# Two-layer latent/context backbone with convolution, gated feed-forward and bidirectional retention

A Trainium2 kernel in raw Bass, and a series of changes to it. Each change is traced through the code, then its result is given.

The kernel keeps the token matrix `X` in SBUF and runs a modulated convolution block, a gated feed-forward block, four retention heads, a second feed-forward block and a final norm. SP streams weight blocks into a four-slot ring `w_raw`; ScalarE copies each block to `w_hi`, VectorE subtracts to get `w_lo`, and PE multiplies the high and low parts into PSUM. PSUM slot `p` is banks 3p to 3p+2, while banks 6 and 7 serve the `ada` modulation products and transposes, whose weights Pool loads. Each engine runs its own instruction stream, and counting semaphores such as `hi_ready`, `lo_ready`, `unit_done`, `slot_read` and `h_lo_ready` order producers, consumers and the reuse of slots.

## The inputs

The reference program's inputs, by name, type and shape:

~~~text
x: float32 [1, 512, 1024]
c: float32 [1, 1024]
ctx: float32 [1, 256, 1024]
c_ctx: float32 [1024]
ada_w: float32 [2, 1024, 6144]
ada_b: float32 [2, 6144]
norm1_g: float32 [2, 1024]
norm2_g: float32 [2, 1024]
conv_pw1_w: float32 [1, 1024, 2048]
conv_pw1_b: float32 [1, 2048]
conv_dw_w: float32 [1, 31, 1024]
conv_dw_b: float32 [1, 1024]
conv_ln_g: float32 [1, 1024]
conv_ln_b: float32 [1, 1024]
conv_pw2_w: float32 [1, 1024, 1024]
conv_pw2_b: float32 [1, 1024]
ret_w_in: float32 [1, 1024, 5120]
ret_w_out: float32 [1, 1024, 1024]
ret_decay_f: float32 [1, 4]
ret_decay_b: float32 [1, 4]
ret_gn_f: float32 [1, 1024]
ret_gn_b: float32 [1, 1024]
ffn_w_in: float32 [2, 1024, 5632]
ffn_dw_w: float32 [2, 3, 2816]
ffn_dw_b: float32 [2, 2816]
ffn_w_out: float32 [2, 2816, 1024]
final_g: float32 [1024]
~~~

## The kernel

This version passes the check below. Parts that the changes do not touch are left out, as marked.

~~~python
from contextlib import ExitStack
import concourse.bass as bass
from concourse import mybir
F32 = mybir.dt.float32
F32R = mybir.dt.float32r
ALU = mybir.AluOpType
ACT = mybir.ActivationFunctionType
ds = bass.ds
P = 128
D = 1024
KT = D // P
LAT, CTX = 512, 256
TOK = LAT + CTX
LT, CT = LAT // P, CTX // P
PART = CTX
DEPTH = 2
F = ((8 * D // 3 + 127) // 128) * 128
FT = F // P
TAPS = 31
PAD = TAPS // 2
CTX_PAD = PAD + LAT + PAD
PADW = CTX_PAD + CTX + PAD
CTX_OUT = LAT + PAD
OUTW = CTX_OUT + CTX
HEADS, DH = 4, 256
GRID_W = 64
ROWS = LAT // GRID_W
NORM_EPS, GN_EPS = 1e-6, 1e-5
CHUNKS = [FT - 16, 8, 8]
RING = 4
PW1, PW2 = 0, KT
FFN0 = PW2 + KT // 2
FFN_BLOCKS = FT + 4 * len(CHUNKS)
RET = FFN0 + FFN_BLOCKS
RET_OUT = RET + 5 * HEADS
FFN1 = RET_OUT + KT // 2
BLOCKS = FFN1 + FFN_BLOCKS
UNITS = 2 * BLOCKS
NORM_PARTS = [3, 3, 3, 3, 2, 2]
PARTS_BEFORE = [sum(NORM_PARTS[:n]) for n in range(7)]
FULL = KT // 2
def tail_uses(parts):
    return FULL + (KT - FULL) * parts
S_XT = 0
S_PW1 = S_XT + 12
S_LN = S_PW1 + 2 * KT
S_PW2 = S_LN + 2
S_FFN0 = S_PW2 + 3 * KT
S_FFN = FT + KT * (len(CHUNKS) - 1)
S_RET = S_FFN0 + S_FFN + tail_uses(3)
HEAD_USES = 8
S_RET_OUT = S_RET + HEAD_USES * HEADS
S_FFN1 = S_RET_OUT + tail_uses(2)
S_OUT = S_FFN1 + S_FFN + tail_uses(2)
X_FFN0 = 3 * KT
X_RET_OUT = X_FFN0 + 2 * KT + tail_uses(3)
X_FFN1 = X_RET_OUT + tail_uses(2)
SQ_BEFORE = {2: 0, 3: 3 * KT, 4: 3 * KT + tail_uses(3), 5: 3 * KT + tail_uses(3) + tail_uses(2)}
ADDS_BEFORE = {2: 0, 3: 3 * (KT - 1), 4: 3 * (KT - 1) + tail_uses(3) - 1, 5: 3 * (KT - 1) + tail_uses(3) + tail_uses(2) - 2}
PARTS_DONE = {2: 0, 3: 2 * KT, 4: 2 * KT + 8, 5: 2 * KT + 12}
LN_TILES = [[0, 1], [2, 3], [4, 5], [6, 7]]
# ... lines 62 to 76 left out
ADA_B = 0
NORM1, NORM2 = 96, 112
PW1_B, DW_B, LN_G, LN_B, PW2_B, FFN_DW_B, FINAL_G, C_COL = 128, 144, 152, 160, 168, 176, 220, 228
DW_W = 256
FFN_DW_W = 512
GROUP = 4
PE_TAPS = 9
DVE_TAPS = TAPS - PE_TAPS
def backbone(nc, x, c, ctx_tok, c_ctx, ada_w, ada_b, norm1_g, norm2_g, pw1_w, pw1_b, dw_w, dw_b, ln_g, ln_b,
             pw2_w, pw2_b, ret_w_in, ret_w_out, decay_f, decay_b, gn_f, gn_b, ffn_w_in, ffn_dw_w, ffn_dw_b,
             ffn_w_out, final_g, eye, ages, tri_low, tri_up, rope_row, rope_col, token_cols, out):
    with ExitStack() as stack:
        def sb(name, shape, dt=F32, where=stack):
            return where.enter_context(nc.sbuf_tensor(name, shape, dt))
        def sem(name):
            return stack.enter_context(nc.semaphore(name))
        X = sb("X", [P, KT, TOK])
# ... lines 94 to 133 left out
        with ExitStack() as ph:
# ... lines 135 to 138 left out
            V = sb("V", [P, LT, DH], F32, ph)
# ... lines 140 to 165 left out
        prow = tmp[:, :, :].rearrange("p a b -> p (a b)")[:, 0:768].rearrange("p (a b) -> p a b", b=P)
        otok = conv[:, :, :].rearrange("p a b -> p (a b)")[:, 0:LT * D].rearrange("p (t d) -> p t d", t=LT)
        ps = stack.enter_context(nc.psum_tensor("ps", [P, 8, 512], F32))
        raw_ready = [sem(f"raw_ready{r}") for r in range(RING)]
        hi_ready = sem("hi_ready")
        lo_ready = sem("lo_ready")
        unit_done = sem("unit_done")
        slot_read = [sem("slot_read0"), sem("slot_read1")]
        par_rows = sem("par_rows")
        tap_rows = sem("tap_rows")
        consts_in = sem("consts_in")
        eye_in = sem("eye_in")
        ages_in = sem("ages_in")
        tokens_in = [sem("tokens_in0"), sem("tokens_in1"), sem("tokens_in2")]
        ada_first_in = [sem(f"ada_first_in{g}") for g in range(4)]
        part_done = sem("part_done")
        stat_sq = sem("stat_sq")
        stat_used = sem("stat_used")
        filled = sem("filled")
# ... lines 185 to 242 left out
        LATS, CTXS = slice(0, LAT), slice(LAT, TOK)
        def part(t):
            return slice(t * PART, (t + 1) * PART)
        def groups(both):
            return [(0, LATS), (1, CTXS)] if both else [(0, LATS)]
# ... lines 248 to 257 left out
        def taps_at(layer):
            return 4 * FT * layer
# ... lines 260 to 263 left out
        def _(sp):
            for n, (lo, rows, src) in enumerate([
# ... lines 266 to 273 left out
                    (FFN_DW_B, 44, ffn_dw_b.rearrange("l (t p) -> (l t) p", p=P)),
                    (FINAL_G, 8, final_g.rearrange("(t p) -> t p", p=P)),
                    (C_COL, 8, c.rearrange("b (t p) -> (b t) p", p=P)),
                    (C_COL + 8, 8, c_ctx.rearrange("(t p) -> t p", p=P)),
                    (DW_W, 128, dw_w[0].rearrange("k (t p) -> (k t) p", p=P)[0:128]),
                    (DW_W + 128, 120, dw_w[0].rearrange("k (t p) -> (k t) p", p=P)[128:248]),
                    (FFN_DW_W, 66, ffn_dw_w[0].rearrange("k (t p) -> (k t) p", p=P)),
                    (FFN_DW_W + 128, 66, ffn_dw_w[1].rearrange("k (t p) -> (k t) p", p=P))]):
                r0 = lo % P
                sp.dma_start(prow[r0:r0 + rows, lo // P, :], src).then_inc(par_rows if n < 12 else tap_rows, 16)
                if n == 0:
                    sp.dma_start(ident[:], eye).then_inc(eye_in, 16)
            for dst, src in ((rrow[:], rope_row), (rcol[:], rope_col), (tcol[:], token_cols),
                             (decay_log[:, 0:HEADS], decay_f.to_broadcast([P, HEADS])),
                             (decay_log[:, HEADS:], decay_b.to_broadcast([P, HEADS]))):
                sp.dma_start(dst, src).then_inc(consts_in, 16)
            def load(unit, r, src):
                if not (isinstance(unit, int) and unit < RING):
                    sp.wait_ge(lo_ready, unit - (RING - 1))
                k = src.shape[0] // P
                sp.dma_start(w_raw[:, r, 0:k * P].rearrange("p (k n) -> p k n", n=P),
# ... lines 295 to 309 left out
            def load_ffn(first, layer):
                w_in, w_out = ffn_w_in[layer], ffn_w_out[layer]
                f = 0
                for n in CHUNKS:
# ... lines 314 to 316 left out
                    f += n
            sp.wait_ge(ada_done, 4)
            load_pairs(PW1, pw1_w[0], D, KT)
            load_cols(PW2, pw2_w[0], KT // 2)
# ... lines 321 to 328 left out
            for t in range(2):
                for jj in range(KT // 2):
                    n = 4 * t + jj
                    sp.wait_ge(slot_read[n % 2], (S_OUT + n) // 2 + 1)
                    cols = slice(2 * jj * P, 2 * (jj + 1) * P)
                    sp.dma_start(out[0].rearrange("(t p) d -> p t d", p=P)[:, 2 * t:2 * t + 2, cols],
                                 otok[:, 2 * t:2 * t + 2, cols]).then_inc(stored, 16)
            sp.wait_ge(stored, 16 * KT)
        @block.gpsimd
        def _(pool):
            nc.gpsimd.memset(mean_of[:], 1.0 / D).then_inc(filled, 1)
            nc.gpsimd.memset(eps[:, 0:1], NORM_EPS).then_inc(filled, 1)
            nc.gpsimd.memset(eps[:, 1:2], GN_EPS).then_inc(filled, 1)
            nc.gpsimd.memset(silu_c[:], 0.0).then_inc(filled, 1)
            def load_group(layer, col, done):
                for half in range(2):
                    pool.wait_ge(ada_done, done + half)
                    rows = slice(half * D // 2, (half + 1) * D // 2)
                    pool.dma_start(ada[:, half], ada_w[layer][rows, ds(col, GROUP * P)]
                                   .rearrange("(k p) n -> p k n", p=P)).then_inc(ada_in[half], 16)
            for m in range(4):
                for half in range(2):
                    if m == 3:
                        pool.wait_ge(ada_done, half + 1)
                    if m == 0 and half:
                        pool.wait_ge(par_rows, 16 * 12)
                    rows = slice(half * D // 2, (half + 1) * D // 2)
                    pool.dma_start(ada_first[m][:, half], ada_w[0][rows, m * GROUP * P:(m + 1) * GROUP * P]
                                   .rearrange("(k p) n -> p k n", p=P)).then_inc(ada_first_in[m], 16)
            with pool.Fori(0, KT) as i:
                load_group(0, i * (GROUP * P) + 4 * GROUP * P, 4 * i + 7)
                load_group(1, i * (GROUP * P), 4 * i + 9)
            with pool.Fori(0, 4) as i:
                load_group(1, i * (GROUP * P) + KT * GROUP * P, 2 * i + 39)
            for h in range(HEADS):
                if h == 0:
                    pool.wait_ge(h_lo_ready, KT * PARTS_BEFORE[4])
                    for dst, src in ((iota, ages), (tlow, tri_low), (tup, tri_up)):
                        pool.dma_start(dst[:], src).then_inc(ages_in, 16)
                else:
                    pool.wait_ge(y_step, 3 * h)
                for n, g in enumerate((gn_f, gn_b)):
                    pool.dma_start(gn_row[:, n, :], g[:, h * DH:(h + 1) * DH].to_broadcast([P, DH])) \
                        .then_inc(gn_in, 16)
        @block.tensor
        def _(pe):
            def mm(o, a, b, first, last):
                return nc.tensor.matmul(o, a, b, start=first, stop=last, skip_group_check=True)
            def slot_free(s, half):
                p = s % 2
                if half is None:
                    half = s // 2
                if not (isinstance(half, int) and half < 1):
                    pe.wait_ge(slot_read[p], half)
            def unit_product(unit, r, kt, src, streams, ready=None, done=unit_done, ks=None):
# ... lines 384 to 394 left out
                return m
            def slot(p, bank):
                return ps[:, 3 * p + bank, :]
            def pair_block(blk, q, s, half, src, both, ready):
# ... lines 399 to 404 left out
            def sum_squares(norm, t):
                g = PARTS_BEFORE[norm] + t
                pe.wait_ge(ssq_ready, add_count(norm, KT - 1, t))
                pe.wait_ge(std_ready, g - 1)
                mm(stat_bank(norm, t), mean_of[:], rstd[:, part(t)], True, True).then_inc(sq_summed, 1)
            def sum_tiles(norm, t, n_at, steps, src):
                for n in range(steps):
# ... lines 412 to 446 left out
            def out_phase_norm(blk, s, kt, src, both, ready, norm, middle=None):
                full_units(2 * blk, s, FULL, kt, src, both, ready, middle)
                by_parts(2 * blk + FULL, s + FULL, kt, src, 3 if both else 2, norm)
            def ada_products(m):
                if not isinstance(m, int) or m:
                    pe.wait_ge(ada_row_ready, m)
                first = isinstance(m, int) and m < 4
                for half in range(2):
                    if first:
                        pe.wait_ge(ada_first_in[m], 32)
                    else:
                        pe.wait_ge(ada_in[half], 16 * m - 48)
                    w = ada_first[m][:, half] if first else ada[:, half]
                    for k in range(KT // 2):
                        o = mm(ps[32 * k:32 * k + 32, 6, :], silu_c[:, half * (KT // 2) + k, :], w[:, k, :],
                               half == 0, half == 1)
                    o.then_inc(ada_done, 1)
            def ada_transposes(m):
                pe.wait_ge(ada_row_ready, m + 1)
                if not isinstance(m, int) or m:
                    pe.wait_ge(mod_sum, m)
                for t in range(GROUP):
                    o = nc.tensor.transpose(ps[:, 7, t * P:(t + 1) * P], ada_row(m)[:, t * P:(t + 1) * P], ident[:])
                o.then_inc(ada_T, 1)
            def token_transposes(t):
                pe.wait_ge(tokens_in[t], 32)
                for jj in range(KT // 2):
                    s = S_XT + 4 * t + jj
                    slot_free(s, None)
                    for a in range(2):
                        for tt in range(2):
                            m = nc.tensor.transpose(slot(s % 2, 0)[:, a * PART + tt * P:a * PART + (tt + 1) * P],
                                                    xin[:, 2 * t + tt, (2 * jj + a) * P:(2 * jj + a + 1) * P], ident[:])
                    m.then_inc(xT_done, 1)
            def token_squares(t):
                sum_tiles(0, t, 4 * t, 4, lambda n: [first_squares(t, n)[:, a, :] for a in range(2)])
            pe.wait_ge(eye_in, 16)
            token_transposes(0)
            token_transposes(1)
            pe.wait_ge(par_rows, 16 * 12)
            pe.wait_ge(tap_rows, 16 * 4)
            for j, rows in enumerate((128, 116, 128, 120, 66, 66)):
                m = nc.tensor.transpose(ps[:, 6 + j // 4, (j % 4) * P:(j % 4) * P + rows], prow[0:rows, j, :],
                                        ident[0:rows, 0:rows])
            m.then_inc(par_T, 1)
            pe.wait_ge(filled, 4)
            token_squares(0)
            token_transposes(2)
            pe.wait_ge(silu_c_ready, 2)
            ada_products(0)
            token_squares(1)
            for m in range(1, 4):
                ada_products(m)
                ada_transposes(m - 1)
                if m == 1:
                    token_squares(2)
            ada_transposes(3)
            def conv_taps(b, p):
                n = b + S_PW1 // 2
                pe.wait_ge(slot_read[1], n)
                pe.wait_ge(diag_ready, b + 1)
                pe.wait_ge(u_lo_ready, b + 1)
                for k in range(PE_TAPS):
                    for a, u in ((diag_hi, u_hi), (diag_hi, u_lo), (diag_lo, u_hi)):
                        first, last = k == 0 and a is diag_hi and u is u_hi, k == PE_TAPS - 1 and a is diag_lo
                        mm(slot(1, 0), a[:, p, k, :], u[:, k:k + LAT], first, last)
                        m = mm(slot(1, 2)[:, 0:CTX], a[:, p, k, :], u[:, CTX_OUT + k:OUTW + k], first, last)
                m.then_inc(conv_done, 1)
            def pw1_body(i):
                for q in range(2):
                    b = 2 * i + q
                    pe.wait_ge(slot_read[0], b + S_PW1 // 2)
                    if isinstance(i, int) and b == 0:
                        for t in range(3):
                            if t == 2:
                                ada_products(4)
                            for h in range(2):
                                o = slot(0, 2)[:, h * CTX:(h + 1) * CTX] if t == 2 else slot(0, h)[:, part(t)]
                                unit_product(h, h, KT, (H_hi, H_lo), [(o, part(t))], (h_lo_ready, KT * t),
                                             unit_done if t == 2 else None)
                    else:
                        for h in range(2):
                            unit_product(4 * i + (2 * q + h), 2 * q + h, KT, (H_hi, H_lo),
                                         [(slot(0, h), LATS), (slot(0, 2)[:, h * CTX:(h + 1) * CTX], CTXS)])
                            if h == 0:
                                ada_products(4 * i + (2 * q + 4))
                    ada_transposes(4 * i + (2 * q + 4))
                    ada_products(4 * i + (2 * q + 5))
                    if not (isinstance(i, int) and b == 0):
                        conv_taps(2 * i + (q - 1), 1 - q)
                    ada_transposes(4 * i + (2 * q + 5))
            pw1_body(0)
            with pe.Fori(1, KT // 2) as i:
                pw1_body(i)
            ada_products(20)
            conv_taps(KT - 1, 1)
            ada_transposes(20)
            slot_free(S_LN, None)
            for j in range(KT):
                if j == KT - 1:
                    ada_products(21)
                pe.wait_ge(slot_read[1], S_PW1 // 2 + j + 1)
                mm(slot(0, 0), mean_of[:], conv[:, j, 0:LAT], j == 0, j == KT - 1)
                m = mm(slot(0, 2)[:, 0:CTX], mean_of[:], conv[:, j, CTX_OUT:OUTW], j == 0, j == KT - 1)
            m.then_inc(mu_summed, 1)
            ada_transposes(21)
            def variance(t):
                sum_tiles(1, t, 12 + KT * t, KT, lambda n: [norm_buf[n % 4][:, part(t)]])
            for t in range(3):
                variance(t)
            src = (H_hi, H_lo)
            for t in range(3):
                for i in range(4):
                    n = 4 * t + i
# ... lines 561 to 568 left out
            def ffn(blk, s, layer, both):
                norm = 2 + 2 * layer
                last = 2 if both else 1
                H = (H_hi, H_lo)
# ... lines 573 to 619 left out
            for h in range(HEADS):
# ... lines 621 to 639 left out
                if h == 0:
                    pe.wait_ge(h_lo_ready, h_at + 3 * KT)
                    token_major(blk, toks2(1)).then_inc(unit_done, 2)
                blk += 1
# ... lines 644 to 697 left out
        def _(act):
            A = nc.scalar.activation
            def split_hi(unit, r):
                if isinstance(unit, int):
                    if unit >= UNITS:
                        return
                    act.wait_ge(raw_ready[r], 16 * (unit // RING + 1))
                    if unit >= RING:
                        act.wait_ge(unit_done, unit - (RING - 1))
                A(w_hi[:, r, :], w_raw[:, r, :], ACT.Copy).then_inc(hi_ready, 1)
            def split_hi_at(base, i, off):
                unit = base + off
# ... lines 710 to 712 left out
                act.wait_ge(unit_done, 4 * i + (unit - (RING - 1)))
                A(w_hi[:, unit % RING, :], w_raw[:, unit % RING, :], ACT.Copy).then_inc(hi_ready, 1)
            def bank(p, b):
                return ps[:, 3 * p + b, :]
            def square(norm, u, w, t=None):
# ... lines 718 to 723 left out
                A((rstd if u == 0 else sq[:, u % 2])[:, cols], X[:, u, cols], ACT.Square).then_inc(sq_ready, 1)
            def root(norm, t):
                act.wait_ge(sq_summed, PARTS_BEFORE[norm] + t + 1)
                A(rstd[:, part(t)], stat_bank(norm, t), ACT.Sqrt, bias=eps[:, 0:1]).then_inc(std_ready, 1)
            def norm_hi(norm, t, tiles):
                n_at = KT * (PARTS_BEFORE[norm] + t)
                def hi(j):
                    b = norm_buf[j % 4][:, part(t)]
                    if norm == 1:
                        act.wait_ge(modulated, KT * t + j + 1)
                        A(H_hi[:, j, part(t)], b, ACT.Copy).then_inc(h_hi_ready, 1)
                    else:
                        A(H_hi[:, j, part(t)], b, ACT.Identity, bias=shift(norm, t, j)).then_inc(h_hi_ready, 1)
                for n, j in enumerate(tiles):
                    act.wait_ge(scaled, n_at + j + 1)
                    if norm != 1:
                        hi(j)
                        continue
                    b = norm_buf[j % 4][:, part(t)]
                    A(b, b, ACT.Silu, scale=par[:, LN_G + j:LN_G + j + 1], bias=par[:, LN_B + j:LN_B + j + 1]) \
                        .then_inc(modulated, 1)
                    if n:
                        hi(tiles[n - 1])
                if norm == 1 and tiles:
                    hi(tiles[-1])
            def ada_copy(m):
                act.wait_ge(ada_done, 2 * m + 2)
                if not isinstance(m, int) or m:
                    act.wait_ge(ada_T, m)
                A(ada_row(m), ps[:, 6, :], ACT.Copy).then_inc(ada_row_ready, 1)
            for t in range(LT):
                act.dma_start(xin[:, t, :], x[0, t * P:(t + 1) * P, :]).then_inc(tokens_in[t // 2], 16)
# ... lines 756 to 759 left out
            for v in range(2):
                A(silu_c[:, :, v], par[:, C_COL + 8 * v:C_COL + 8 * v + 8], ACT.Silu).then_inc(silu_c_ready, 1)
            def token_squares(t):
                for jj in range(KT // 2):
                    s = S_XT + 4 * t + jj
                    act.wait_ge(slot_read[s % 2], s // 2 + 1)
                    if jj >= 2:
                        act.wait_ge(stat_used, 3 * t + jj - 1)
                    A(first_squares(t, jj), X[:, 2 * jj:2 * jj + 2, part(t)], ACT.Square).then_inc(stat_sq, 1)
            token_squares(0)
            token_squares(1)
            root(0, 0)
            ada_copy(0)
            token_squares(2)
            root(0, 1)
            ada_copy(1)
            root(0, 2)
            ada_copy(2)
            split_hi(0, 0)
            split_hi(1, 1)
            ada_copy(3)
            for t in range(3):
                norm_hi(0, t, range(KT))
                if t == 0:
                    split_hi(2, 2)
                    A(tap_hi[:], par[:, DW_W:DW_W + PE_TAPS * KT], ACT.Copy).then_inc(taps_split, 1)
            act.wait_ge(taps_split, 2)
            act.wait_ge(h_lo_ready, 3 * KT)
            def pw1_body(i):
                for q in range(2):
                    split_hi_at(2 * PW1, i, 2 * q + 3)
                    ada_copy(4 * i + (2 * q + 4))
                    split_hi_at(2 * PW1, i, 2 * q + 4)
                    act.wait_ge(unit_done, 4 * i + (2 * q + 2))
                    b = par[:, ds(2 * i + (PW1_B + KT + q), 1)]
                    A(rstd[:, LATS], bank(0, 1), ACT.Sigmoid, bias=b)
                    A(rstd[:, CTXS], bank(0, 2)[:, CTX:], ACT.Sigmoid, bias=b).then_inc(sig_ready, 1)
                    ada_copy(4 * i + (2 * q + 5))
                    for k in range(PE_TAPS):
                        A(diag_hi[:, q, k, :], ident[:], ACT.Copy, scale=tap_hi[:, ds(2 * i + (KT * k + q), 1)].bitcast(F32))
                        a = A(diag_lo[:, q, k, :], ident[:], ACT.Copy, scale=tap_lo[:, ds(2 * i + (KT * k + q), 1)])
                    a.then_inc(diag_ready, 1)
                    act.wait_ge(slot_read[0], 2 * i + (S_PW1 // 2 + q + 1))
                    if not (isinstance(i, int) and q == 0):
                        act.wait_ge(conv_done, 2 * i + q)
                    A(u_hi[:], upad[q], ACT.Copy).then_inc(u_hi_ready, 1)
            pw1_body(0)
            with act.Fori(1, KT // 2) as i:
# ... lines 808 to 811 left out
            def center_squares(t):
                for j in range(KT):
                    if t == 0 or j < KT - 1:
                        act.wait_ge(centered, (0, 8, 15)[t] + j + 1)
                    else:
                        act.wait_ge(slot_read[t - 1], S_LN // 2 + 1)
                    if j >= 4:
                        act.wait_ge(stat_used, 9 + 7 * t + j - 3)
# ... lines 820 to 880 left out
            def out_phase_norm(blk, s, x_at, both, layer, gate_at, norm):
                for u in range(FULL):
                    p = u % 2
                    split_hi(2 * blk + u + 3, (u + 3) % RING)
                    act.wait_ge(unit_done, 2 * blk + u + 1)
                    act.wait_ge(x_updated, x_at + u - 1)
                    gated(p, both, [mod[:, layer, gate_at + u, m:m + 1] for m in range(2)])
                    act.wait_ge(x_updated, x_at + u + 1)
                    square(norm, u, TOK if both else LAT)
                split_hi(2 * blk + 7, 3)
                by_parts(2 * blk + FULL, FULL, s, x_at, FULL, 3 if both else 2, layer, gate_at, norm, PARTS_DONE[norm],
                         tail_steps(norm))
                norm_end(2 * blk, norm, 2 if both else 1)
# ... lines 894 to 902 left out
            def ffn(blk, s, layer, both, x_at):
                f = 0
                for c_no, n in enumerate(CHUNKS):
                    act.wait_ge(x_updated, x_at)
                    def pairs(i):
                        for q in range(2):
                            g_at = layer * FT + f + q
                            if not (isinstance(i, int) and q == 0):
                                split_hi_at(2 * blk, i, 2 * q + 3)
                            split_hi_at(2 * blk, i, 2 * q + 4)
                            act.wait_ge(unit_done, 4 * i + (2 * blk + 2 * q + 2))
                            w1 = par[:, ds(2 * i + (FFN_DW_W + layer * P + FT + f + q), 1)]
                            b = par[:, ds(2 * i + (FFN_DW_B + g_at), 1)]
                            a = A(tmp[:, q, LATS], bank(q, 1), ACT.Identity, scale=w1, bias=b)
                            if both:
                                a = A(tmp[:, q, CTXS], bank(q, 2)[:, CTX:], ACT.Identity, scale=w1, bias=b)
                            a.then_inc(g_first, 1)
                            w = TOK if both else LAT
                            act.wait_ge(g_taps, (8 if both else 4) * i + (taps_at(layer) + (4 if both else 2) * (f + q + 1)))
                            A(tmp[:, q, 0:w], tmp[:, q, 0:w], ACT.Silu).then_inc(g_silu, 1)
                            act.wait_ge(slot_read[q], i + (s // 2 + 1))
                            A(mid_hi[:, ds(2 * i + q, 1), 0:w], m32[:, q:q + 1, 0:w], ACT.Copy).then_inc(mid_hi_ready, 1)
                    if c_no == 0:
                        pairs(0)
                    with act.Fori(1 if c_no == 0 else 0, n // 2) as i:
                        pairs(i)
                    f += n
                    blk, s = blk + n, s + n
                    if c_no < len(CHUNKS) - 1:
                        out_phase(blk, s, x_at, both, layer, 40)
                    else:
                        out_phase_norm(blk, s, x_at, both, layer, 40, 3 + 2 * layer)
                    blk, s, x_at = blk + 4, s + KT, x_at + KT
            ffn(FFN0, S_FFN0, 0, True, X_FFN0)
            split_hi(2 * RET + 4, (2 * RET + 4) % RING)
            act.wait_ge(consts_in, 16 * 5)
            A(ngam[:], decay_log[:], ACT.Exp).then_inc(lg_step, 1)
            act.wait_ge(lg_step, 2)
            for h in range(HEADS):
                for d in range(2):
                    A(zeta[:, h, d, :], tcol[:, 2 + 2 * d:4 + 2 * d], ACT.Exp,
                      scale=lgam[:, HEADS * d + h:HEADS * d + h + 1]).then_inc(zeta_ready, 1)
            def y_parts(h):
                act.wait_ge(yT_done, h + 1)
                for f in range(2):
                    A(y_hi[:, 2 * h + f, :], ps[:, 6 + f, :], ACT.Copy).then_inc(y_hi_ready, 1)
            for h in range(HEADS):
                blk, s = RET + 5 * h, S_RET + HEAD_USES * h
                ab = slice(h, h + 1), slice(HEADS + h, HEADS + h + 1)
                u = 2 * blk
                if h:
                    split_hi(u + 3, (u + 3) % RING)
                act.wait_ge(age_ready, 2 * h + 2)
                A(decay[:, 0, :], decay[:, 0, :], ACT.Exp, scale=lgam[:, ab[0]])
                A(decay[:, 1, :], decay[:, 1, :], ACT.Exp, scale=ngam[:, ab[1]]).then_inc(decay_exp, 1)
                if h:
                    split_hi(u + 4, (u + 4) % RING)
                split_hi(u + 5, (u + 5) % RING)
                if h:
                    y_parts(h - 1)
                split_hi(u + 6, (u + 6) % RING)
                act.wait_ge(unit_done, 2 * (blk + 2) + 2)
                A(V[:].rearrange("p a b -> p (a b)"), ps[:, 0:2, :].rearrange("p a b -> p (a b)"), ACT.Copy)
                A(vctx.rearrange("p a b -> p (a b)"), ps[:, 2, :], ACT.Copy).then_inc(slot_read[0], 1)
                split_hi(u + 7, (u + 7) % RING)
                split_hi(u + 8, (u + 8) % RING)
                act.wait_ge(score_done, 7 * h + 1)
                A(state[:].rearrange("p d f v -> p (d f v)"), ps[:, 3:5, :].rearrange("p a b -> p (a b)"),
                  ACT.Copy).then_inc(slot_read[1], 1)
                act.wait_ge(score_read, LT * (h + 1))
                A(decay[:, 0, :], iota[:], ACT.Exp, scale=lgam[:, ab[0]], bias=lgam[:, ab[0]])
                A(decay[:, 1, :], iota[:], ACT.Exp, scale=ngam[:, ab[1]], bias=lgam512[:, ab[1]]).then_inc(decay_exp, 1)
                for d in range(2):
                    act.wait_ge(unit_done, 2 * (blk + 3 + d) + 2)
# ... lines 977 to 991 left out
            for n in range(8):
# ... lines 993 to 997 left out
                A(otok[:, 2 * t:2 * t + 2, 2 * jj * P:2 * (jj + 1) * P],
                  bank(p, 0).rearrange("p (t n) -> p t n", t=2), ACT.Copy).then_inc(slot_read[p], 1)
        @block.vector
        def _(dve):
            v = nc.vector
            def bank(p, b):
                return ps[:, 3 * p + b, :]
            def split_lo(unit, r):
                if isinstance(unit, int) and unit >= UNITS:
                    return
                dve.wait_ge(hi_ready, unit + 1)
                v.tensor_tensor(w_lo[:, r, :], w_raw[:, r, :], w_hi[:, r, :].bitcast(F32), ALU.subtract) \
                    .then_inc(lo_ready, 1)
            def recip(norm, t):
                g = PARTS_BEFORE[norm] + t
                dve.wait_ge(std_ready, g + 1)
                v.reciprocal(rstd[:, part(t)], rstd[:, part(t)]).then_inc(rstd_ready, 1)
                dve.wait_ge(rstd_ready, g + 1)
            def add_squares(norm, u, w, t=None):
# ... lines 1017 to 1021 left out
                v.tensor_tensor(rstd[:, cols], rstd[:, cols], sq[:, u % 2, cols], ALU.add).then_inc(ssq_ready, 1)
            def norm_scale(norm, t, tiles):
                for j in tiles:
                    b = norm_buf[j % 4][:, part(t)]
                    if j >= 4:
                        dve.wait_ge(h_lo_ready, KT * (PARTS_BEFORE[norm] + t) + j - 3)
                    if norm == 1:
                        o = v.tensor_tensor(b, conv_part(j, t), rstd[:, part(t)], ALU.mult)
# ... lines 1030 to 1033 left out
                    o.then_inc(scaled, 1)
            def norm_lo(norm, t, tiles):
                for j in tiles:
                    dve.wait_ge(h_hi_ready, KT * (PARTS_BEFORE[norm] + t) + j + 1)
                    dst, b, hi = H_lo[:, j, part(t)], norm_buf[j % 4][:, part(t)], H_hi[:, j, part(t)].bitcast(F32)
                    if norm == 1:
                        o = v.tensor_tensor(dst, b, hi, ALU.subtract)
                    else:
                        o = v.scalar_tensor_tensor(dst, b, shift(norm, t, j), hi, ALU.add, ALU.subtract)
                    o.then_inc(h_lo_ready, 1)
            def normed(norm, t):
                norm_scale(norm, t, range(3))
                for j in range(KT):
                    if j + 3 < KT:
                        norm_scale(norm, t, [j + 3])
                    norm_lo(norm, t, [j])
            def two(ap):
                return ap.unsqueeze(2).to_broadcast([P, ap.shape[1], 2])
            def ada_sum(m, layer, g):
                dve.wait_ge(ada_T, m + 1)
                v.tensor_reduce(mod[:, layer, GROUP * g:GROUP * (g + 1), :],
                                ps[:, 7, :].rearrange("p (t j c) -> p t c j", j=4, c=32)[:, :, 0:2, :],
                                mybir.AxisListType.X, ALU.add).then_inc(mod_sum, 1)
            def modulation(m, layer, t0, t1, at):
                dve.wait_ge(mod_sum, m + 1)
                v.tensor_tensor(mod[:, layer, t0:t1, :], mod[:, layer, t0:t1, :],
                                two(par[:, ADA_B + 48 * layer + t0:ADA_B + 48 * layer + t1]), ALU.add) \
                    .then_inc(mod_ready, 1)
                at += 1
                dve.wait_ge(mod_ready, at)
                for sub, (col, g) in enumerate(((8, NORM1), (32, NORM2))):
                    if t0 <= col < t1:
                        v.scalar_tensor_tensor(gain[:, layer, sub], mod[:, layer, col:col + KT, :], 1.0,
                                               two(par[:, g + KT * layer:g + KT * (layer + 1)]), ALU.add, ALU.mult) \
                            .then_inc(mod_ready, 1)
# ... lines 1069 to 1081 left out
                        .then_inc(slot_read[s % 2], 1)
            for p in range(2):
                dve.wait_ge(slot_read[p], S_PW1 // 2)
            dve.wait_ge(par_ready, 1)
            recip(0, 0)
            recip(0, 1)
            ada_sum(0, 0, 0)
            recip(0, 2)
            ada_sum(1, 0, 1)
            ada_sum(2, 0, 2)
            split_lo(0, 0)
            split_lo(1, 1)
            ada_sum(3, 0, 3)
            modulation(3, 0, 0, 16, 0)
            dve.wait_ge(mod_ready, 2)
            for t in range(3):
                normed(0, t)
                if t == 0:
                    split_lo(2, 2)
                    dve.wait_ge(taps_split, 1)
                    v.tensor_tensor(tap_lo[:], par[:, DW_W:DW_W + PE_TAPS * KT], tap_hi[:].bitcast(F32), ALU.subtract) \
                        .then_inc(taps_split, 1)
            dve.wait_ge(h_lo_ready, 3 * KT)
            for b in upad:
                for lo, hi in ((0, PAD), (PAD + LAT, CTX_PAD), (CTX_PAD + CTX, PADW)):
                    o = v.memset(b[:, lo:hi], 0.0)
            o.then_inc(padded, 1)
            def taps(b, ks):
                row = conv[:, b, 0:OUTW]
                for k in ks:
                    n = b * DVE_TAPS + k - PE_TAPS
# ... lines 1113 to 1126 left out
            for b in range(KT):
# ... lines 1128 to 1136 left out
                v.scalar_tensor_tensor(upad[b % 2][:, CTX_PAD:CTX_PAD + CTX], bank(0, 2)[:, 0:CTX], bias, rstd[:, CTXS],
                                       ALU.add, ALU.mult).then_inc(slot_read[0], 1)
                dve.wait_ge(slot_read[0], S_PW1 // 2 + b + 1)
                ada_sum(4 + 2 * b, 0, 4 + b)
                taps(b, range(PE_TAPS, PE_TAPS + 11))
                if b:
                    merge(b - 1)
                dve.wait_ge(u_hi_ready, b + 1)
                v.tensor_tensor(u_lo[:], upad[b % 2], u_hi[:].bitcast(F32), ALU.subtract).then_inc(u_lo_ready, 1)
                ada_sum(5 + 2 * b, 1, b)
                taps(b, range(PE_TAPS + 11, TAPS))
# ... lines 1148 to 1153 left out
            def center(t):
                for j in range(KT):
                    last = j == KT - 1
                    mean = bank(0, 0)[:, part(t)] if t < 2 else bank(0, 2)[:, 0:PART]
                    v.tensor_tensor(conv_part(j, t), conv_part(j, t), mean, ALU.subtract) \
                        .then_inc(slot_read[t - 1] if last and t else centered, 1)
            dve.wait_ge(mu_summed, 1)
            for t in range(3):
                center(t)
            ada_sum(21, 1, 9)
            dve.wait_ge(centered, 8)
            dve.wait_ge(slot_read[0], S_LN // 2 + 1)
            dve.wait_ge(slot_read[1], S_LN // 2 + 1)
            recip(1, 0)
            normed(1, 0)
# ... lines 1169 to 1240 left out
            def out_phase_norm(blk, s, x_at, both, norm):
                for u in range(FULL):
                    split_lo(2 * blk + u + 3, (u + 3) % RING)
                    dve.wait_ge(x_updated, x_at - KT + u + 1)
                    residual(s, x_at, 0, u, both, u)
                    if u:
                        add_squares(norm, u, TOK if both else LAT)
                split_lo(2 * blk + 7, 3)
                final = norm == 5
                by_parts(2 * blk + FULL, FULL, s, x_at, FULL, 3 if both else 2, norm,
                         (lambda t, i: None) if final else tail_before(norm), final_step if final else tail_after(norm))
                split_lo(2 * blk + 11, 3)
                if not final:
                    norm_end(norm, 2 if both else 1)
# ... lines 1255 to 1317 left out
            def rotate(p, dst, scale, n, frees=None):
                for f in range(2):
                    n_at = n + 4 * f
                    if f == 0:
                        cs = [rrow[:, a, :].unsqueeze(2).to_broadcast([P, ROWS, GRID_W]) for a in range(2)]
                    else:
                        cs = [rcol[:, a, :].unsqueeze(1).to_broadcast([P, ROWS, GRID_W]) for a in range(2)]
                    if n_at:
                        dve.wait_ge(rot_step, n_at)
                    src = bank(p, f)
                    v.scalar_tensor_tensor(grid(cosd), grid(src), scale, cs[0], ALU.mult, ALU.mult).then_inc(rot_step, 1)
                    for a in range(2):
                        to, frm = slice(64 * a, 64 * a + 64), slice(64 - 64 * a, 128 - 64 * a)
                        o = v.scalar_tensor_tensor(grid(rot, to), grid(src, frm), scale, cs[1][to], ALU.mult, ALU.mult)
                        if f == 1 and a == 1 and frees is not None:
                            o.then_inc(slot_read[p], 1)
                            dve.wait_ge(slot_read[p], frees)
                        else:
                            o.then_inc(rot_step, 1)
                            dve.wait_ge(rot_step, n_at + 2 + a)
                    v.tensor_tensor(dst[:, f, :], cosd, rot, ALU.add).then_inc(rot_step, 1)
            def y_parts(h):
                dve.wait_ge(y_hi_ready, 2 * h + 2)
                for f in range(2):
                    v.tensor_tensor(y_lo[:, 2 * h + f, :], ps[:, 6 + f, :], y_hi[:, 2 * h + f, :].bitcast(F32),
                                    ALU.subtract).then_inc(y_lo_ready, 1)
            for h in range(HEADS):
                blk, s = RET + 5 * h, S_RET + HEAD_USES * h
                u = 2 * blk
                if h:
                    split_lo(u + 3, (u + 3) % RING)
                def ages_of_keys():
                    v.tensor_scalar(decay[:, 0, :], iota[:], tcol[:, 0:1], 0.0, ALU.subtract, ALU.max).then_inc(age_ready, 1)
                    v.tensor_scalar(decay[:, 1, :], iota[:], tcol[:, 1:2], 0.0, ALU.subtract, ALU.min).then_inc(age_ready, 1)
                if h:
                    dve.wait_ge(qdec_ready, 2 * h)
                    ages_of_keys()
                split_lo(u + 4, (u + 4) % RING)
                dve.wait_ge(unit_done, 2 * blk + 2)
                if h:
                    dve.wait_ge(yT_done, h)
                if h == 0:
                    dve.wait_ge(h_lo_ready, KT * PARTS_BEFORE[4])
                rotate(0, qT, DH ** -0.5, 15 * h, s // 2 + 1)
                if h == 0:
                    dve.wait_ge(ages_in, 16 * 3)
                    ages_of_keys()
                split_lo(u + 5, (u + 5) % RING)
                if h:
                    y_parts(h - 1)
                split_lo(u + 6, (u + 6) % RING)
                dve.wait_ge(decay_exp, 2 * h + 1)
                v.tensor_tensor(decay[:, 0, 0:P], decay[:, 0, 0:P], tup[:], ALU.mult)
                v.tensor_tensor(decay[:, 1, LAT - P:LAT], decay[:, 1, LAT - P:LAT], tlow[:], ALU.mult) \
                    .then_inc(decay_ready, 1)
                dve.wait_ge(unit_done, 2 * (blk + 1) + 2)
# ... lines 1374 to 1383 left out
                for j in range(LT):
# ... lines 1385 to 1391 left out
                    v.tensor_tensor(scores[:, 1, at1:at1 + (j + 1) * P], b[:, 0:(j + 1) * P],
                                    decay[:, 1, LAT - (j + 1) * P:], ALU.mult).then_inc(score_read, 1)
                dve.wait_ge(decay_exp, 2 * h + 2)
                dve.wait_ge(rot_step, 15 * h + 15)
# ... lines 1396 to 1444 left out
_INS = ["x", "c", "ctx", "c_ctx", "ada_w", "ada_b", "norm1_g", "norm2_g", "conv_pw1_w", "conv_pw1_b", "conv_dw_w",
# ... lines 1446 to 1467 left out
def kernel(**inputs):
# ... lines 1469 to 1474 left out
    for name, a in [(n, _np.ascontiguousarray(inputs[n])) for n in _INS] + list(shape_constants().items()):
        arrays[f"in_{name}"] = a
        args.append(nc.dram_tensor(f"in_{name}", a.shape, _mybir.dt.from_np(a.dtype), kind="ExternalInput").ap())
    args.append(nc.dram_tensor("out", (1, LAT, D), _mybir.dt.float32, kind="ExternalOutput").ap())
# ... lines 1479 to 1482 left out
~~~

## The check

Each version is built for the chip and then run in the instruction-level simulator with its race detector on. The run must end, and the outputs must be finite and agree with the reference within bounds. A version can fail by a data race (a PSUM bank conflict among them), a semaphore race, a deadlock, NaN or inf, wrong values, a read of memory that it has not written, or a refusal by the build. The simulator fills memory that was never written with NaN and refuses most reads of bytes that still belong to an earlier tile.

## Change 1, to the kernel above

This one passes the check and is taken as given; some later changes start from it.

~~~diff
--- before.py
+++ after.py
@@ -495,11 +495,10 @@
             pe.wait_ge(silu_c_ready, 2)
             ada_products(0)
             token_squares(1)
+            token_squares(2)
             for m in range(1, 4):
                 ada_products(m)
                 ada_transposes(m - 1)
-                if m == 1:
-                    token_squares(2)
             ada_transposes(3)
             def conv_taps(b, p):
                 n = b + S_PW1 // 2
@@ -769,20 +768,19 @@
             token_squares(0)
             token_squares(1)
             root(0, 0)
-            ada_copy(0)
             token_squares(2)
             root(0, 1)
+            ada_copy(0)
+            root(0, 2)
             ada_copy(1)
-            root(0, 2)
-            ada_copy(2)
             split_hi(0, 0)
             split_hi(1, 1)
+            ada_copy(2)
+            split_hi(2, 2)
             ada_copy(3)
+            A(tap_hi[:], par[:, DW_W:DW_W + PE_TAPS * KT], ACT.Copy).then_inc(taps_split, 1)
             for t in range(3):
                 norm_hi(0, t, range(KT))
-                if t == 0:
-                    split_hi(2, 2)
-                    A(tap_hi[:], par[:, DW_W:DW_W + PE_TAPS * KT], ACT.Copy).then_inc(taps_split, 1)
             act.wait_ge(taps_split, 2)
             act.wait_ge(h_lo_ready, 3 * KT)
             def pw1_body(i):
@@ -1089,18 +1087,18 @@
             recip(0, 2)
             ada_sum(1, 0, 1)
             ada_sum(2, 0, 2)
+            ada_sum(3, 0, 3)
+            modulation(3, 0, 0, 16, 0)
             split_lo(0, 0)
             split_lo(1, 1)
-            ada_sum(3, 0, 3)
-            modulation(3, 0, 0, 16, 0)
+            dve.wait_ge(taps_split, 1)
+            v.tensor_tensor(tap_lo[:], par[:, DW_W:DW_W + PE_TAPS * KT], tap_hi[:].bitcast(F32), ALU.subtract) \
+                .then_inc(taps_split, 1)
             dve.wait_ge(mod_ready, 2)
             for t in range(3):
                 normed(0, t)
                 if t == 0:
                     split_lo(2, 2)
-                    dve.wait_ge(taps_split, 1)
-                    v.tensor_tensor(tap_lo[:], par[:, DW_W:DW_W + PE_TAPS * KT], tap_hi[:].bitcast(F32), ALU.subtract) \
-                        .then_inc(taps_split, 1)
             dve.wait_ge(h_lo_ready, 3 * KT)
             for b in upad:
                 for lo, hi in ((0, PAD), (PAD + LAT, CTX_PAD), (CTX_PAD + CTX, PADW)):
~~~

## Change 2, on top of change 1

~~~diff
--- before.py
+++ after.py
@@ -768,19 +768,19 @@
             token_squares(0)
             token_squares(1)
             root(0, 0)
+            ada_copy(0)
             token_squares(2)
             root(0, 1)
-            ada_copy(0)
+            ada_copy(1)
             root(0, 2)
-            ada_copy(1)
+            ada_copy(2)
             split_hi(0, 0)
             split_hi(1, 1)
-            ada_copy(2)
-            split_hi(2, 2)
             ada_copy(3)
-            A(tap_hi[:], par[:, DW_W:DW_W + PE_TAPS * KT], ACT.Copy).then_inc(taps_split, 1)
             for t in range(3):
                 norm_hi(0, t, range(KT))
+                if t == 0:
+                    split_hi(2, 2)
             act.wait_ge(taps_split, 2)
             act.wait_ge(h_lo_ready, 3 * KT)
             def pw1_body(i):
~~~

The change restores the earlier ScalarE order of `ada_copy`, `token_squares(2)` and `root`, puts `split_hi(2, 2)` back after the first `norm_hi`, and deletes the `tap_hi` copy before that loop. Two things are to be checked: whether `ada_copy(1)` ahead of `root(0, 2)` fits the tensor engine's order, and whether `tap_hi` is written and `taps_split` reaches each value waited for.

On PE, `token_squares(2)` stands before the loop, and `ada_products(1)` needs `ada_row_ready` at 1, from `ada_copy(0)`. That copy needs `ada_done` at 2, from `ada_products(0)`, which PE has already issued. `ada_copy(1)` needs `ada_done` at 4 and `ada_T` at 1, from `ada_products(1)` and `ada_transposes(0)`. Neither waits for `root(0, 2)`, so `ada_copy(1)` may precede it.

The deleted copy wrote `tap_hi` and made the first increment of `taps_split`. The second is the `tap_lo` subtraction on VectorE, which stands behind `dve.wait_ge(taps_split, 1)`. The semaphore stays at 0, and VectorE stops there, ahead of `normed(0, t)`.

No `norm_scale` then raises `scaled`, so ScalarE stops in the first `norm_hi`, waiting for `scaled` at 1; its own `act.wait_ge(taps_split, 2)` lies further on. No `norm_lo` raises `h_lo_ready`, so PE, past `ada_transposes(3)`, stops at the first product of `pw1_body(0)`. VectorE waits for an increment that ScalarE no longer contains, while ScalarE and PE wait for VectorE: a deadlock.

Verdict: it deadlocks.

Result: the version deadlocked.

~~~text
DeadlockException: Deadlock detected!
simulate(): machine quiescent with 64 timeline(s) still parked — deadlock:
  core 0 I-1090: parked on DeviceAcquire { device: Engine { engine: PE, component: WAIT_STAGE }, role: OTHER, parts: DeviceParts { mask: 65535, mode: 0 } }
  core 0 I-1090: parked on SemWait { wait: SyncWait { sync_type: semaphore, id: 150, ant_name: Some("h_lo_ready"), wait_mode: sem_ge_imm, wait_value: Some(1), wait_reg: None }, receive_overhead_ns: 29 }
  core 0 I-1091: parked on DeviceAcquire { device: Engine { engine: PE, component: WAIT_STAGE }, role: OTHER, parts: DeviceParts { mask: 65535, mode: 0 } }
  core 0 I-1092: parked on DeviceAcquire { device: Engine { engine: PE, component: WAIT_STAGE }, role: OTHER, parts: DeviceParts { mask: 65535, mode: 0 } }
[cut]
~~~

## Change 3, on top of change 1

~~~diff
--- before.py
+++ after.py
@@ -772,15 +772,15 @@
             root(0, 1)
             ada_copy(0)
             root(0, 2)
-            ada_copy(1)
+            for m in range(1, 4):
+                ada_copy(m)
             split_hi(0, 0)
             split_hi(1, 1)
-            ada_copy(2)
-            split_hi(2, 2)
-            ada_copy(3)
             A(tap_hi[:], par[:, DW_W:DW_W + PE_TAPS * KT], ACT.Copy).then_inc(taps_split, 1)
             for t in range(3):
                 norm_hi(0, t, range(KT))
+                if t == 0:
+                    split_hi(2, 2)
             act.wait_ge(taps_split, 2)
             act.wait_ge(h_lo_ready, 3 * KT)
             def pw1_body(i):
@@ -1344,22 +1344,17 @@
                 u = 2 * blk
                 if h:
                     split_lo(u + 3, (u + 3) % RING)
-                def ages_of_keys():
-                    v.tensor_scalar(decay[:, 0, :], iota[:], tcol[:, 0:1], 0.0, ALU.subtract, ALU.max).then_inc(age_ready, 1)
-                    v.tensor_scalar(decay[:, 1, :], iota[:], tcol[:, 1:2], 0.0, ALU.subtract, ALU.min).then_inc(age_ready, 1)
+                if h == 0:
+                    dve.wait_ge(ages_in, 16 * 3)
                 if h:
                     dve.wait_ge(qdec_ready, 2 * h)
-                    ages_of_keys()
+                v.tensor_scalar(decay[:, 0, :], iota[:], tcol[:, 0:1], 0.0, ALU.subtract, ALU.max).then_inc(age_ready, 1)
+                v.tensor_scalar(decay[:, 1, :], iota[:], tcol[:, 1:2], 0.0, ALU.subtract, ALU.min).then_inc(age_ready, 1)
                 split_lo(u + 4, (u + 4) % RING)
                 dve.wait_ge(unit_done, 2 * blk + 2)
                 if h:
                     dve.wait_ge(yT_done, h)
-                if h == 0:
-                    dve.wait_ge(h_lo_ready, KT * PARTS_BEFORE[4])
                 rotate(0, qT, DH ** -0.5, 15 * h, s // 2 + 1)
-                if h == 0:
-                    dve.wait_ge(ages_in, 16 * 3)
-                    ages_of_keys()
                 split_lo(u + 5, (u + 5) % RING)
                 if h:
                     y_parts(h - 1)
~~~

The change runs `ada_copy` 1 to 3 before any `split_hi`, returns `split_hi(2, 2)` to after the first `norm_hi`, and computes the first head's ages before `rotate`, without the `h_lo_ready` wait. Two things are to be checked: whether the remaining waits order earlier accesses before the writes of `rotate`, and whether `decay` is free and `iota` and `tcol` are loaded when the ages are computed.

The deleted wait asked for `h_lo_ready` at 8 × 12 = 96, every `norm_lo` of norms 0 to 3. Pool waits for the same 96 before it issues the loads of `iota`, `tlow` and `tup`, each adding 16 to `ages_in`. `dve.wait_ge(ages_in, 16 * 3)` now precedes `rotate`, and 48 is the full count of those loads. It passes only after the 96th `norm_lo` has finished, so those accesses are ordered before the writes of `cosd`, `rot` and `dst`.

For later heads the ages were already written ahead of `dve.wait_ge(unit_done, 2 * blk + 2)`, so `decay` can be filled while that block's products are pending. Head 0 has no earlier head's decays to protect, and the work of the feed-forward block, which norm 3 consumes, lies behind the 96. `iota` has landed at 48. `tcol` counts on `consts_in`; the `hi_ready` wait that the ages now precede is fed by `split_hi(2 * RET + 4, (2 * RET + 4) % RING)`, which ScalarE issues before `act.wait_ge(consts_in, 16 * 5)`, so neither that wait nor the `unit_done` wait, on units split earlier still, carried the order. `rotate` already read `rrow`, counted on `consts_in` too, behind those waits in a version that passes, so the order stands ahead of the head loop. At start-up the splits only move later, and VectorE's first `split_lo` follows `ada_sum(3, 0, 3)`.

Verdict: it passes the check.

Result: the version passed the check.

## Change 4, to the kernel above

~~~diff
--- before.py
+++ after.py
@@ -538,17 +538,20 @@
             pw1_body(0)
             with pe.Fori(1, KT // 2) as i:
                 pw1_body(i)
+            def mean_tiles(tiles):
+                for j in tiles:
+                    pe.wait_ge(slot_read[1], S_PW1 // 2 + j + 1)
+                    mm(slot(0, 0), mean_of[:], conv[:, j, 0:LAT], j == 0, j == KT - 1)
+                    m = mm(slot(0, 2)[:, 0:CTX], mean_of[:], conv[:, j, CTX_OUT:OUTW], j == 0, j == KT - 1)
+                return m
             ada_products(20)
+            slot_free(S_LN, None)
+            mean_tiles(range(KT - 2))
             conv_taps(KT - 1, 1)
             ada_transposes(20)
-            slot_free(S_LN, None)
-            for j in range(KT):
-                if j == KT - 1:
-                    ada_products(21)
-                pe.wait_ge(slot_read[1], S_PW1 // 2 + j + 1)
-                mm(slot(0, 0), mean_of[:], conv[:, j, 0:LAT], j == 0, j == KT - 1)
-                m = mm(slot(0, 2)[:, 0:CTX], mean_of[:], conv[:, j, CTX_OUT:OUTW], j == 0, j == KT - 1)
-            m.then_inc(mu_summed, 1)
+            mean_tiles([KT - 2])
+            ada_products(21)
+            mean_tiles([KT - 1]).then_inc(mu_summed, 1)
             ada_transposes(21)
             def variance(t):
                 sum_tiles(1, t, 12 + KT * t, KT, lambda n: [norm_buf[n % 4][:, part(t)]])
~~~

The change wraps the mean matmuls in `mean_tiles` and issues the first `KT - 2` tiles before `conv_taps(KT - 1, 1)`, with the last two after `ada_transposes(20)`. Two things are to be checked: whether the sums in `slot(0, 0)` and `slot(0, 2)` stay intact across the matmuls issued between them, and whether each `slot_read[1]` and `slot_free` wait can be met before the last `conv_taps` is issued.

`slot(0, 0)` and `slot(0, 2)` are PSUM banks 0 and 2, started at `j == 0`. Between tiles PE issues `conv_taps(KT - 1, 1)` into `slot(1, 0)` and `slot(1, 2)`, banks 3 and 5, `ada_transposes(20)` into bank 7 and `ada_products(21)` into bank 6. The Trainium skill's page "PSUM — Partial Sum Buffer" confines the clearing done by a starting matmul to the bank that it writes. The written-bits of banks 0 and 2 survive, and all eight tiles add up before `mu_summed` lets `center` read.

`S_LN` is 28, so `slot_free(S_LN, None)` asks for `slot_read[0]` at 14: 6, plus one `upad` write per convolution block. The eighth needs from PE nothing later than block 7's units, issued inside the loop.

Tiles 0 to 5 ask for `slot_read[1]` at 7 to 12. The loop's last pass issued `conv_taps(6, 0)`, which already waited for 6 + 6 = 12. Tile 6 asks for 13, which `conv_taps(KT - 1, 1)` itself awaits, and tile 7 asks for 14 after those taps are issued. No wait depends on a PE instruction still to come.

Verdict: it passes the check.

Result: the version passed the check.

## Change 5, on top of change 1

~~~diff
--- before.py
+++ after.py
@@ -499,6 +499,8 @@
             for m in range(1, 4):
                 ada_products(m)
                 ada_transposes(m - 1)
+                if m == 1:
+                    token_squares(2)
             ada_transposes(3)
             def conv_taps(b, p):
                 n = b + S_PW1 // 2
@@ -772,15 +774,15 @@
             root(0, 1)
             ada_copy(0)
             root(0, 2)
-            ada_copy(1)
+            for m in range(1, 4):
+                ada_copy(m)
             split_hi(0, 0)
             split_hi(1, 1)
-            ada_copy(2)
-            split_hi(2, 2)
-            ada_copy(3)
             A(tap_hi[:], par[:, DW_W:DW_W + PE_TAPS * KT], ACT.Copy).then_inc(taps_split, 1)
             for t in range(3):
                 norm_hi(0, t, range(KT))
+                if t == 0:
+                    split_hi(2, 2)
             act.wait_ge(taps_split, 2)
             act.wait_ge(h_lo_ready, 3 * KT)
             def pw1_body(i):
~~~

The change adds a `token_squares(2)` call after `ada_transposes(0)`, keeping the one before the loop, and runs `ada_copy` 1 to 3 before `split_hi`, with `split_hi(2, 2)` after the first `norm_hi`. Two things are to be checked: whether the `split_hi`, `split_lo` and `taps_split` order lets every wait be met, and whether `stat_used` and `sq_summed` have the counts that their waiters assume.

VectorE issues `ada_sum` 0 to 3 and `modulation` before `split_lo(0, 0)`, so ScalarE's `ada_copy` 1 to 3 need nothing behind that split. The two splits, `tap_hi` with `taps_split` at 1, then `tap_lo` with 2, follow in matching order, and unit 2 is split after the first part on both engines. Those waits can be met.

`token_squares(2)` now runs twice on PE with the same arguments, so both calls write `stat_bank(0, 2)`. The first call brings `sq_summed` to 3, which is all that `root(0, 2)` waits for before ScalarE reads that bank. The second call stands behind `ada_products(1)` and `ada_transposes(0)`, which wait for `ada_row_ready` at 1, from `ada_copy(0)`, the step just before `root(0, 2)`. The call's own waits equal the first call's, which passed before `root(0, 2)` could run.

So PE rewrites the bank while ScalarE may be reading it, a PSUM bank conflict. The surplus also puts `sq_summed` at 4, which `root(1, 0)` would accept early, and overfills `stat_used`; those waits come later.

Verdict: it fails with a data race.

Result: the version failed with a data race.

~~~text
PsumBankConflict: PSUM bank conflict (core 0): Activation READ(ps) and the earlier PE WRITE(ps) both use PSUM bank 5, partitions 0-31, and nothing orders them: the earlier instruction is PE instruction #99 and engine Activation is only synchronized with PE instructions through #86. Two engines may not access one 2048-byte PSUM bank within the same 32-partition quadrant at the same time, reads included and whether or not their bytes overlap (here partitions 0-127 on PE and 0-127 on Activation): the bank is one single-ported RAM per partition and the hardware does not arbitrate. On trn2 the NEFF runs to completion and NRT reports TRAINIUM_NC_ERROR_TYPE_PSUM_COLLISION (NRT_EXEC_COMPLETED_WITH_ERR, code 1004), a colliding read can return corrupted data and a colliding Activation or DVE write is mostly dropped; measured for every pairing of a PE write, an Activation read or write and a DVE read or write in one block, clean across quadrants and across banks. Order the two with a semaphore wait, or put them on different banks. (neuron-cc's scheduler fences such pairs, in a pass concourse does not run; Tile serializes the accesses to each PSUM bank.)
[cut]
~~~

## Change 6, on top of change 3

~~~diff
--- before.py
+++ after.py
@@ -280,7 +280,7 @@
                     (FFN_DW_W, 66, ffn_dw_w[0].rearrange("k (t p) -> (k t) p", p=P)),
                     (FFN_DW_W + 128, 66, ffn_dw_w[1].rearrange("k (t p) -> (k t) p", p=P))]):
                 r0 = lo % P
-                sp.dma_start(prow[r0:r0 + rows, lo // P, :], src).then_inc(par_rows if n < 12 else tap_rows, 16)
+                sp.dma_start(prow[r0:r0 + rows, lo // P, :], src).then_inc(par_rows, 16)
                 if n == 0:
                     sp.dma_start(ident[:], eye).then_inc(eye_in, 16)
             for dst, src in ((rrow[:], rope_row), (rcol[:], rope_col), (tcol[:], token_cols),
@@ -351,7 +351,7 @@
                     if m == 3:
                         pool.wait_ge(ada_done, half + 1)
                     if m == 0 and half:
-                        pool.wait_ge(par_rows, 16 * 12)
+                        pool.wait_ge(par_rows, 16 * 16)
                     rows = slice(half * D // 2, (half + 1) * D // 2)
                     pool.dma_start(ada_first[m][:, half], ada_w[0][rows, m * GROUP * P:(m + 1) * GROUP * P]
                                    .rearrange("(k p) n -> p k n", p=P)).then_inc(ada_first_in[m], 16)
@@ -483,8 +483,7 @@
             pe.wait_ge(eye_in, 16)
             token_transposes(0)
             token_transposes(1)
-            pe.wait_ge(par_rows, 16 * 12)
-            pe.wait_ge(tap_rows, 16 * 4)
+            pe.wait_ge(par_rows, 16 * 16)
             for j, rows in enumerate((128, 116, 128, 120, 66, 66)):
                 m = nc.tensor.transpose(ps[:, 6 + j // 4, (j % 4) * P:(j % 4) * P + rows], prow[0:rows, j, :],
                                         ident[0:rows, 0:rows])
@@ -492,9 +491,9 @@
             pe.wait_ge(filled, 4)
             token_squares(0)
             token_transposes(2)
+            token_squares(1)
             pe.wait_ge(silu_c_ready, 2)
             ada_products(0)
-            token_squares(1)
             token_squares(2)
             for m in range(1, 4):
                 ada_products(m)
@@ -772,15 +771,15 @@
             root(0, 1)
             ada_copy(0)
             root(0, 2)
-            for m in range(1, 4):
-                ada_copy(m)
+            ada_copy(1)
             split_hi(0, 0)
             split_hi(1, 1)
+            ada_copy(2)
+            split_hi(2, 2)
+            ada_copy(3)
             A(tap_hi[:], par[:, DW_W:DW_W + PE_TAPS * KT], ACT.Copy).then_inc(taps_split, 1)
             for t in range(3):
                 norm_hi(0, t, range(KT))
-                if t == 0:
-                    split_hi(2, 2)
             act.wait_ge(taps_split, 2)
             act.wait_ge(h_lo_ready, 3 * KT)
             def pw1_body(i):
@@ -932,7 +931,6 @@
                         out_phase_norm(blk, s, x_at, both, layer, 40, 3 + 2 * layer)
                     blk, s, x_at = blk + 4, s + KT, x_at + KT
             ffn(FFN0, S_FFN0, 0, True, X_FFN0)
-            split_hi(2 * RET + 4, (2 * RET + 4) % RING)
             act.wait_ge(consts_in, 16 * 5)
             A(ngam[:], decay_log[:], ACT.Exp).then_inc(lg_step, 1)
             act.wait_ge(lg_step, 2)
@@ -953,8 +951,7 @@
                 act.wait_ge(age_ready, 2 * h + 2)
                 A(decay[:, 0, :], decay[:, 0, :], ACT.Exp, scale=lgam[:, ab[0]])
                 A(decay[:, 1, :], decay[:, 1, :], ACT.Exp, scale=ngam[:, ab[1]]).then_inc(decay_exp, 1)
-                if h:
-                    split_hi(u + 4, (u + 4) % RING)
+                split_hi(u + 4, (u + 4) % RING)
                 split_hi(u + 5, (u + 5) % RING)
                 if h:
                     y_parts(h - 1)
@@ -1086,19 +1083,18 @@
             ada_sum(0, 0, 0)
             recip(0, 2)
             ada_sum(1, 0, 1)
+            split_lo(0, 0)
+            split_lo(1, 1)
             ada_sum(2, 0, 2)
+            split_lo(2, 2)
             ada_sum(3, 0, 3)
             modulation(3, 0, 0, 16, 0)
-            split_lo(0, 0)
-            split_lo(1, 1)
             dve.wait_ge(taps_split, 1)
             v.tensor_tensor(tap_lo[:], par[:, DW_W:DW_W + PE_TAPS * KT], tap_hi[:].bitcast(F32), ALU.subtract) \
                 .then_inc(taps_split, 1)
             dve.wait_ge(mod_ready, 2)
             for t in range(3):
                 normed(0, t)
-                if t == 0:
-                    split_lo(2, 2)
             dve.wait_ge(h_lo_ready, 3 * KT)
             for b in upad:
                 for lo, hi in ((0, PAD), (PAD + LAT, CTX_PAD), (CTX_PAD + CTX, PADW)):
~~~

The change counts all parameter rows on `par_rows`, moves `token_squares(1)` ahead of `ada_products(0)`, interleaves the first weight splits with the `ada` steps, and delays `split_hi(2 * RET + 4)` past the first `decay` exponentials. Two things are to be checked: whether `w_hi` and `w_lo` are free of pending readers when first written, and whether the first head's `age_ready` and `hi_ready` waits can all be met.

Units 0, 1 and 2 go to slots 0, 1 and 2. With `RING = 4` the previous holder of a slot would be unit − 4, which does not exist here, so no earlier unit's reader is pending. Each `split_hi` needs only `raw_ready[r]`, whose loads need `ada_done` at 4, and each `split_lo` needs `hi_ready`. `split_hi(0, 0)` follows `ada_copy(1)`, and `split_lo(0, 0)` follows `ada_sum(1, 0, 1)`, whose `ada_T` at 2 needs `ada_copy(1)`, `ada_sum(0, 0, 0)` and the `ada_products(2)` that PE issues first, none of which waits for a split. `split_lo(2, 2)` needs `ada_copy(2)`, which also asks for `ada_T` at 2. Both `par_rows` waits ask for 256, the full sum of sixteen loads. PE's `token_squares(1)` needs squares that ScalarE issues ahead of `ada_copy(0)`, so it can stand before `ada_products(0)`.

In head 0 VectorE writes both ages after `ages_in` reaches 48, bringing `age_ready` to 2, and only then issues `split_lo(u + 4, (u + 4) % RING)`. ScalarE waits for that 2, runs the exponentials and issues `split_hi(u + 4, (u + 4) % RING)`, which needs `unit_done` at u + 1, from the head's first unit. Its increment brings `hi_ready` to u + 5, which VectorE awaits. Pool's age loads wait for `h_lo_ready`, not for this split.

Verdict: it passes the check.

Result: the version passed the check.
